# A change to a kernel

A Trainium2 kernel in Tile. Each change is traced through the code before it is run; then its result is given, and at the end why.

## The inputs

From the reference program:

~~~python
D_MODEL = 1024
BATCH = 1
SEQ = 1024
DEPTH = 2
CHUNK = 64
N_AB = (DEPTH + 1) // 2
N_C = DEPTH // 2
RMS_EPS = 1e-6
RG_WIDTH = D_MODEL
RG_BLOCKS = 16
RG_BLOCK = RG_WIDTH // RG_BLOCKS
RG_CONV = 4
RG_C = 8.0
HG_HEADS = 8
HG_DK = D_MODEL // HG_HEADS
HG_DV = D_MODEL // HG_HEADS
HG_KW = HG_HEADS * HG_DK
HG_VW = HG_HEADS * HG_DV
AB_SPLITS = (RG_WIDTH, RG_WIDTH, HG_KW, HG_KW, HG_VW, HG_VW)
AB_IN = sum(AB_SPLITS)
AB_OUT = RG_WIDTH + HG_VW
RW_HEAD = 64
RW_HEADS = D_MODEL // RW_HEAD
RW_WIDTH = RW_HEADS * RW_HEAD
RW_DECAY_LORA = 64
RW_AAA_LORA = 64
RW_GN_EPS = 64e-5
kernel_name = "hybrid_rglru_hgrn2_rwkv7_trunk"
_first_inputs = setup_inputs
_narrow_inputs = setup_inputs
~~~

The reference program's inputs, by name, type and shape:

~~~text
x: float32 [1, 1024, 1024]
pre_norm: float32 [2, 1024]
post_norm: float32 [2, 1024]
ab_w_in: float32 [1, 1024, 6144]
ab_w_out: float32 [1, 2048, 1024]
rg_conv_w: float32 [1, 4, 1024]
rg_conv_b: float32 [1, 1024]
rg_w_a: float32 [1, 16, 64, 64]
rg_b_a: float32 [1, 1024]
rg_w_x: float32 [1, 16, 64, 64]
rg_b_x: float32 [1, 1024]
rg_lambda: float32 [1, 1024]
hg_lower_bounds: float32 [3, 1024]
hg_out_norm: float32 [1, 128]
rw_mu: float32 [1, 6, 1024]
rw_w_in: float32 [1, 4, 1024, 1024]
rw_w_out: float32 [1, 1024, 1024]
rw_w0: float32 [1, 1024]
rw_w1: float32 [1, 1024, 64]
rw_w2: float32 [1, 64, 1024]
rw_a0: float32 [1, 1024]
rw_a1: float32 [1, 1024, 64]
rw_a2: float32 [1, 64, 1024]
rw_k_k: float32 [1, 1024]
rw_k_a: float32 [1, 1024]
rw_r_k: float32 [1, 16, 64]
rw_ln_w: float32 [1, 1024]
rw_ln_b: float32 [1, 1024]
~~~

## The kernel

This version passes the check below. Parts that the changes do not touch are left out, as marked.

~~~python
from contextlib import ExitStack
import concourse.bass as bass
import concourse.tile as tile
from concourse import mybir
from concourse.masks import make_identity
F32 = mybir.dt.float32
F32R = mybir.dt.float32r
U8 = mybir.dt.uint8
AF = mybir.ActivationFunctionType
ALU = mybir.AluOpType
AX = mybir.AxisListType
PSUM = bass.MemoryType.PSUM
DRAM = bass.MemoryType.DRAM
P = 128
S = 1024
D = 1024
KT = D // P
HALF = 512
EPS = 1e-6
GN_EPS = 64e-5
# ... lines 21 to 32 left out
class Net:
    def __init__(self, tc, ctx, a, out):
        self.tc, self.nc, self.ctx, self.a, self.out = tc, tc.nc, ctx, a, out
        self.const = ctx.enter_context(tc.tile_pool(name="const", bufs=1))
        self.dram = ctx.enter_context(tc.tile_pool(name="dram", bufs=1, space=DRAM))
# ... lines 38 to 47 left out
        self.mgd = [self.dram.tile([P, S], F32, name=f"mgd{k}") for k in range(2 * KT)]
        self.x1d = self.dram.tile([S, D], F32, name="x1d")
    def run(self, until=9):
# ... lines 51 to 60 left out
        self.rd = self.dram.tile([KT, P, S], F32, name="rd")
# ... lines 62 to 68 left out
    def pool(self, name, bufs, **kw):
        return self.tc.tile_pool(name=name, bufs=bufs, reuse_waits="tile", **kw)
    def consts(self):
        nc, c = self.nc, self.const
        self.ident = c.tile([P, P], F32, name="ident")
        make_identity(nc, self.ident)
# ... lines 75 to 83 left out
    def mask_from(self, pool, tmp, name, shape, conds):
        nc = self.nc
        n = 1
        for s in shape:
# ... lines 88 to 91 left out
        if len(shape) == 2:
            view = m.rearrange("p (a b) -> p a b", b=shape[1])
        for pat, base, cm in conds:
            nc.gpsimd.affine_select(out=view, in_=view, pattern=pat, compare_op=ALU.is_ge, fill=0.0,
                                    base=base, channel_multiplier=cm)
# ... lines 97 to 102 left out
    def load_unit(self, first=False):
        nc, i = self.nc, self.order.pop(0)
        parts = []
        for h in range(2):
# ... lines 107 to 109 left out
            nc.scalar.copy(hi, w)
# ... lines 111 to 114 left out
    def unit(self):
        if not self.queue:
            self.queue.append(self.load_unit())
        w = self.queue.pop(0)
# ... lines 119 to 121 left out
    def split(self, x, hi, lo, eng=None):
        self.nc.scalar.copy(hi, x)
# ... lines 124 to 126 left out
        ps = self.psd.tile([P, HALF], F32, name="mm")
# ... lines 128 to 146 left out
        ps = self.dps()[:, 0:256]
# ... lines 148 to 156 left out
    def rstd(self, pool, ss, n, scale, eps):
        nc = self.nc
        r = pool.tile([P, n], F32, name="rstd")
        nc.gpsimd.tensor_scalar(r, ss, scale, eps, ALU.mult, ALU.add)
        nc.gpsimd.tensor_tensor(r, r, self.mhalf[:, 0:n], ALU.pow)
        return r
    def rstd2(self, pool, ss, n, scale, eps):
        nc = self.nc
        v, r, t = (pool.tile([P, n], F32, name=f"{k}{n}") for k in ("rv", "rr", "rt"))
        nc.vector.tensor_scalar(v, ss, scale, eps, ALU.mult, ALU.add)
        nc.scalar.activation(r, v, AF.Sqrt)
        nc.vector.reciprocal(r, r)
        nc.vector.tensor_mul(t, r, r)
        nc.vector.scalar_tensor_tensor(t, t, -0.5, v, ALU.mult, ALU.mult)
        nc.vector.scalar_tensor_tensor(r, t, 1.5, r, ALU.add, ALU.mult)
        return r
    def norm_rows(self, pool, x, sq):
# ... lines 174 to 176 left out
        return self.rstd(pool, ss, 1, 1.0 / D, EPS)
    def layer0(self):
        tc, nc, a = self.tc, self.nc, self.a
        with ExitStack() as cx:
            uh, ul = ([[self.mx.tile([P, HALF], F32R, name=f"x{n}{th}") for _ in range(KT)] for th in range(2)] for n in "hl")
            rgk = cx.enter_context(self.pool("rgk", 1))
            with ExitStack() as c2:
                c = c2.enter_context(self.pool("hgc", 1))
                big = c2.enter_context(self.pool("hgbig", 3))
                trees = []
                dense = self.hgrn_dense(c, big, uh, ul, trees)
                with ExitStack() as c3:
                    xp = c3.enter_context(self.pool("xp", 2))
                    self.warm(xp, 30)
                    gain = xp.tile([P, D], F32, name="gain", bufs=1)
                    xs = []
                    for tt in range(8):
                        x = xp.tile([P, D], F32, name="x", bufs=8)
                        nc.sync.dma_start(out=x, in_=a["x"][tt * P:(tt + 1) * P, :])
                        xs.append(x)
                        if tt == 0:
                            nc.sync.dma_start(out=gain, in_=a["rows"][2:3, :].broadcast_to([P, D]))
                            self.queue.append(self.load_unit(True))
                    for tt, x in enumerate(xs):
                        sq = xp.tile([P, D], F32, name="sq")
# ... lines 202 to 204 left out
                        for kh in range(2):
                            ps = self.pss.tile([P, 4, P], F32, name="sm")
                            for q in range(4):
                                k = kh * 4 + q
                                nc.tensor.transpose(ps[:, q, :], x[:, k * P:(k + 1) * P], self.ident)
# ... lines 210 to 218 left out
                for _ in dense:
# ... lines 220 to 222 left out
                for e2 in range(2):
                    for th in range(2):
                        d = self.dense_t2(w, e2, uh, ul, th)
                        for _ in range(2):
# ... lines 227 to 237 left out
    def warm(self, pool, n):
# ... lines 239 to 241 left out
        ps = self.pss.tile([P, HALF], F32, name="sm")
        self.tc.cur_priority += 100000
        for _ in range(n):
            nc.tensor.matmul(ps, lhsT=z[:, 0:P], rhs=z, start=True, stop=True)
        self.tc.cur_priority -= 100000
    def hgrn_consts(self, c, hp):
# ... lines 248 to 265 left out
        H = [slice(0, 64), slice(64, 128)]
        for h in H:
            nc.vector.tensor_copy(diag[h], m[h, h].rearrange("p (o n) -> p o n", o=1).broadcast_to([64, 4, 64]))
        lev = self.lev = {}
        for b, g, s in ((1, 2, 0), (2, 2, 0), (2, 4, 0), (2, 4, 1), (8, 2, 0), (8, 4, 0), (8, 4, 1)):
# ... lines 271 to 274 left out
            for i, h in enumerate(H):
                nc.vector.tensor_copy(k[h], m[h, 32 * i:32 * i + 32].rearrange("p (o n) -> p o n", o=1)
                                      .broadcast_to([64, 4, 32]))
    def hgrn_dense(self, c, big, uh, ul, trees):
        nc = self.nc
        self.gates, self.slot = set(), 0
        for j in range(4):
            V, G = ([big.tile([P, 4, 256], F32, name=name, bufs=n) for _ in range(2)] for name, n in (("V", 3), ("G", 2)))
            def vpiece(w, tt):
                nc.vector.tensor_copy(V[tt // 4][:, tt % 4, :], self.dense_n(w, uh, ul, tt))
                if tt % 4 == 3:
                    self.gates.add((j, tt // 4, "v"))
            def gpiece(w, tt):
# ... lines 288 to 290 left out
                nc.vector.tensor_mul(G[tt // 4][:, tt % 4, :], ps, sg)
# ... lines 292 to 300 left out
            for th in range(2):
                for hd in range(2):
                    pq = yield from self.dense_t2(w, hd, uh, ul, th)
                    sg = hp.tile([P, HALF], F32, name="sgq")
                    nc.scalar.activation(sg, pq, AF.Sigmoid)
                    Q[th, hd] = hp.tile([P, 896], F32, name="QA", bufs=4)
                    nc.vector.tensor_mul(Q[th, hd][:, 0:768].rearrange("p (n s) -> p n s", s=3)[:, :, 0:2],
                                         pq.rearrange("p (n s) -> p n s", s=2), sg.rearrange("p (n s) -> p n s", s=2))
            w, st = self.unit(), [None, None]
            for th in range(2):
                tr = []
                for hd in range(2):
# ... lines 313 to 321 left out
                    tr.append((Q[th, hd], F, K, V[th][:, :, vs], G[th][:, :, vs], KT + hh))
# ... lines 323 to 340 left out
    def hgrn_half(self, hp, stp, th, j, tr, st, diag, lev):
        nc = self.nc
        ST, tot, QS = [], [], []
        H = [slice(0, 64), slice(64, 128)]
        def scores(i, rhs, w, n, b):
            ps = self.pss.tile([P, 4, 96 // n * w], F32, name="sm")
            K = tr[i][2]
            for c in range(4):
                for h in range(2):
                    o = 2 * c + h
                    out = ps[H[h], c].rearrange("p (n s) -> p n s", s=w * b)[:, :, 0:n * b]
                    nc.tensor.matmul(out, lhsT=K[:, o * 64:o * 64 + 64], rhs=rhs(o), start=True, stop=True)
            return ps
        def put(i, ps, w, b, g, s, mask, dst, src):
            for h in range(2):
                d = ST[i][H[h], :, H[h]].rearrange("p c (n g b) -> p c n g b", g=g, b=b)[:, :, :, dst, :]
                m = mask[H[h]].rearrange("p c (n g b) -> p c n g b", g=d.shape[3], b=b)
                x = ps[H[h]].rearrange("p c (n g b) -> p c n g b", g=w, b=b)[:, :, :, src, :]
                nc.vector.copy_predicated(d, m, x)
        bc = lambda x, *shape: x.broadcast_to([P, *shape])
        keys = lambda K, b: K.rearrange("p (n two b) -> p n two b", two=2, b=b)
        def wider(i, b, pool):
# ... lines 363 to 365 left out
            (nc.gpsimd if pool else nc.vector).tensor_mul(Kw[:, :, 0, :], Kw[:, :, 0, :], bc(tv[:, :, 1:2], N, b))
# ... lines 367 to 369 left out
        for i, (Q, F, K, V, G, row) in enumerate(tr):
# ... lines 371 to 379 left out
            nc.vector.tensor_mul(QB.rearrange("p (n s b) -> p n s b", s=7, b=2)[:, :, 0:7:2, :].rearrange("p n s b -> p n s b"),
                                 q[:, :, 0:3:2].rearrange("p (n s) b -> p n s b", s=4),
                                 f[:, :, 0:1].broadcast_to([P, 256, 2]).rearrange("p (n s) b -> p n s b", s=4))
# ... lines 383 to 386 left out
        for b in (2, 8):
            n = P // b
            for i, (Q, F, K, V, G, row) in enumerate(tr):
# ... lines 390 to 392 left out
                nc.vector.tensor_mul(x[:, :, 5, :], x[:, :, 6, :], bc(t[:, :, 2:3], n, b))
                nc.vector.tensor_mul(x[:, :, 1:4:2, :], x[:, :, 4:6, :], bc(t1, n, 2, b))
# ... lines 395 to 399 left out
                if b == 2:
# ... lines 401 to 403 left out
                    t0 = bc(t[:, :, 0:1], n, b).rearrange("p (n s) b -> p n s b", s=4)
                    QS[i] = Q
                else:
# ... lines 407 to 409 left out
                    t0 = bc(t[:, :, 0:1], n, b)
                    QS[i] = F
                nc.scalar.copy(y(0), v(0))
# ... lines 413 to 417 left out
        for b in (32, 64):
            for i, (Q, F, K, V, G, row) in enumerate(tr):
                Q = QS[i]
                ps = self.pss.tile([P, 4, 64], F32, name="sm")
                if b == 64:
# ... lines 423 to 425 left out
                    nc.scalar.copy(ST[i][0:64, :, 64:128], ps[0:64])
                else:
# ... lines 428 to 432 left out
                    for h in range(2):
                        o = 64 * h
                        nc.scalar.copy(ST[i][o:o + 32, :, o + 32:o + 64], ps[o:o + 32, :, 0:32])
            for i, (Q, F, K, V, G, row) in enumerate(tr):
                tl = tot[i].rearrange("p (n two) -> p n two", two=2)[:, :, 0:1]
                Qw = keys(QS[i], b)
                nc.vector.tensor_mul(Qw[:, :, 1, :], Qw[:, :, 1, :], bc(tl, 256 // b, b))
# ... lines 440 to 443 left out
        for Q, F, K, V, G, row in tr:
            ps = self.pss.tile([P, 4, P], F32, name="sm")
            for c in range(4):
                nc.tensor.transpose(ps[:, c, :], K[:, c * P:(c + 1) * P], self.ident)
            KN.append(hp.tile([P, 4, P], F32, name="KN"))
            nc.scalar.copy(KN[-1], ps)
# ... lines 450 to 452 left out
        for i, (Q, F, K, V, G, row) in enumerate(tr):
            pz = self.pss.tile([P, 4, P], F32, name="sm")
            for c in range(4):
                nc.tensor.matmul(pz[:, c, :], lhsT=KN[i][:, c, :], rhs=V[:, c, :], start=True, stop=True)
# ... lines 457 to 470 left out
        for i, (Q, F, K, V, G, row) in enumerate(tr):
            po.append(self.pss.tile([P, 4, P], F32, name="sm"))
            for c in range(4):
                s = prev[i][c]
                nc.tensor.matmul(po[i][:, c, :], lhsT=ST[i][:, c, :], rhs=V[:, c, :], start=True, stop=(s is None))
# ... lines 476 to 483 left out
            r = self.rstd(hp, ms, 4, 1.0 / P, EPS)
            OG.append(sq)
            for c in range(4):
                nc.vector.scalar_tensor_tensor(sq[:, c, :], po[i][:, c, :], r[:, c:c + 1], G[:, c, :],
                                               ALU.mult, ALU.mult)
            yield
        for i, (Q, F, K, V, G, row) in enumerate(tr):
            ps = self.pss.tile([P, 4, P], F32, name="sm")
            for c in range(4):
                nc.tensor.transpose(ps[:, c, :], OG[i][:, c, :], self.ident)
# ... lines 494 to 497 left out
    def gate_consts(self, c, tmp):
        nc = self.nc
        raws = [tmp.tile([P, KT // 2, P], F32, name="gates", tag="KN") for _ in range(2)]
        self.gh = c.tile([P, KT, 2, P], F32R, name="gh")
        self.gl = c.tile([P, KT, P], F32R, name="gl")
        for h in range(2):
            r, r2 = slice(64 * h, 64 * h + 64), slice(64 - 64 * h, 128 - 64 * h)
            for i, raw in enumerate(raws):
                es = slice(4 * i, 4 * i + 4)
                for nm, q in (("rg_w_a", r), ("rg_w_x", r2)):
                    nc.sync.dma_start(out=raw[r, :, q],
                                      in_=self.a[nm].rearrange("(e two) i j -> two i e j", two=2)[h, :, es])
                nc.gpsimd.tensor_copy(self.gh[r, es, h], raw[r])
                nc.gpsimd.tensor_copy(self.gh[r2, es, h], raw[r])
                nc.gpsimd.tensor_sub(self.gl[r, es], raw[r], self.gh[r, es, h].bitcast(F32))
    def rglru(self, cx, uh, ul):
# ... lines 514 to 544 left out
        for j in range(4):
            wx = self.unit() if j else None
            inst = []
            for e2 in range(2):
                e = 2 * j + e2
                XP = rp.tile([P, 4 + S], F32, name="XP", bufs=2)
                nc.gpsimd.memset(XP[:, 0:4], 0.0)
                for th in range(2):
                    ps = self.dense_t(wx, e2, uh, ul, th) if j else self.first.pop(0)
                    nc.scalar.copy(XP[:, 4 + th * HALF:4 + (th + 1) * HALF], ps)
# ... lines 555 to 583 left out
            for i, (e, th, xc, gr) in enumerate(inst):
                T = TT[:, i]
# ... lines 586 to 599 left out
    def out0(self, cx):
# ... lines 601 to 606 left out
        post = rp.tile([P, D], F32, name="post", bufs=1)
        nc.sync.dma_start(out=post, in_=a["rows"][0:1, :].broadcast_to([P, D]))
        finish, early = iter(()), iter(())
        for th in range(2):
            mh, ml = {}, {}
            for gi, kg in enumerate(order):
                for k in range(kg * 4, kg * 4 + 4):
                    if th == 0:
                        m = up.tile([P, 1 + S], F32, name="ut")[:, 0:HALF]
# ... lines 616 to 622 left out
            if th == 0:
                self.ut = [up.tile([P, 1 + S], F32, name="ut") for _ in range(KT)]
                for k in range(KT):
                    nc.vector.memset(self.ut[k][:, 0:1], 0.0)
            Y = [rp.tile([P, D], F32, name="Y", bufs=4) for _ in range(4)]
            ss = rp.tile([P, 4, 2], F32, name="ss4", bufs=2)
            for dh in range(2):
                ps = [self.pss.tile([P, HALF], F32, name="sm") if dh else self.psd.tile([P, HALF], F32, name="mm") for _ in range(4)]
                for gi, kg in enumerate(order):
# ... lines 632 to 635 left out
                    for i, (k4, t4) in enumerate(steps):
# ... lines 637 to 644 left out
                        if last:
# ... lines 646 to 648 left out
                            nc.vector.tensor_mul(Y[t4][:, ds], ps[t4], post[:, ds])
                            if dh == 1:
                                if t4 == 0:
                                    finish = self.finish(rp, th, Y, ss)
# ... lines 653 to 665 left out
        for j in range(2):
            for e2 in range(2):
                for _ in self.receptance(self.rw[j], j, 0, e2):
                    for _ in range(1 if j == 0 else 2):
                        next(finish, None)
                    next(lora, None)
        for _ in finish:
            next(lora, None)
        for _ in lora:
            pass
        for _ in range(KT):
            next(r1)
    def finish(self, rp, th, Y, ss):
        nc, a = self.nc, self.a
        for t4 in range(4):
            tt = th * 4 + t4
            y = Y[t4]
            s1 = rp.tile([P, 1], F32, name="s1", bufs=2)
            nc.gpsimd.tensor_add(s1, ss[:, t4, 0:1], ss[:, t4, 1:2])
            r = self.rstd(rp, s1, 1, 1.0 / D, EPS)
# ... lines 686 to 694 left out
            s1 = rp.tile([P, 1], F32, name="s1", bufs=2)
            nc.gpsimd.tensor_add(s1, s2[:, 0:1], s2[:, 1:2])
            r = self.rstd(rp, s1, 1, 1.0 / D, EPS)
            nc.vector.tensor_scalar(y, y, r, None, ALU.mult)
            yield
        for k in range(KT):
            ps = self.pss.tile([P, HALF], F32, name="sm")
            for t4 in range(4):
                nc.tensor.transpose(ps[:, t4 * P:(t4 + 1) * P], Y[t4][:, k * P:(k + 1) * P], self.ident)
# ... lines 704 to 706 left out
    def receptance(self, w, j, th, e2):
        ps = yield from self.dense_t2(w, e2, *self.rmix, th)
        o = self.mt.tile([P, HALF], F32, name="r", tag=self.rt[0], bufs=self.rt[1])
        self.nc.scalar.copy(o, ps)
# ... lines 711 to 729 left out
    def mixes(self, mp, p, th, eng=None):
        hi = [mp.tile([P, HALF], F32R, name=f"xh{th}") for _ in range(KT)]
        lo = [mp.tile([P, HALF], F32R, name=f"xl{th}") for _ in range(KT)]
# ... lines 733 to 737 left out
    def lora_consts(self):
# ... lines 739 to 741 left out
        with ExitStack() as cx:
# ... lines 743 to 745 left out
            for i in range(2):
                cols = slice(64 * i, 64 * i + 64)
                mu = self.vec[:, VIDX[f"mu{4 + i}"]:VIDX[f"mu{4 + i}"] + KT].rearrange("p (k o) -> p k o", o=1)
                nc.gpsimd.tensor_mul(s[:, :, cols], u[:, :, cols], mu.broadcast_to([P, KT, 64]))
# ... lines 750 to 753 left out
    def lora(self, th):
        nc = self.nc
        sl, o = slice(th * HALF, (th + 1) * HALF), 1 + th * HALF
        ps = self.pss.tile([P, HALF], F32, name="sm")
# ... lines 758 to 768 left out
        nc.scalar.copy(out[64:128], ps[64:128, :])
        if th:
            self.lora_parts(1, out)
    def lora_parts(self, th, x):
        sl = slice(th * HALF, (th + 1) * HALF)
        for i in range(2):
            r, r2 = slice(64 * i, 64 * i + 64), slice(64 - 64 * i, 128 - 64 * i)
            hi = self.LT[i][r, sl]
            self.nc.scalar.copy(hi, x[r])
            self.nc.vector.tensor_sub(self.LT[i][r2, sl], x[r], hi.bitcast(F32))
    def layer1_consts(self):
        nc, c = self.nc, self.const
        self.egc = c.tile([P, 16, KT], F32, name="egc")
# ... lines 782 to 791 left out
    def layer1_proj(self):
        tc, nc, a = self.tc, self.nc, self.a
        dt = lambda n, s: self.dram.tile(s, F32, name=n)
        self.ard = dt("ard", [16, P, KT, P])
# ... lines 796 to 800 left out
        self.vd = dt("vd", [S, 2, D])
        self.gd = dt("gd", [S, D])
        both = lambda x, y: ((x[0], y[0]), (x[1], y[1]))
        with ExitStack() as cx:
            mp = self.mx
            with ExitStack() as c2:
                lp = c2.enter_context(self.pool("lora", 1))
                self.l2h = [lp.tile([P, D], F32R, name=f"l2h{i}") for i in range(2)]
                self.l2l = lp.tile([P, D], F32R, name="l2l")
                self.LT = [lp.tile([P, S], F32R, name=f"LT{i}") for i in range(2)]
                with ExitStack() as c3:
                    self.mt, self.rt = c3.enter_context(self.pool("mt", 2)), ("r", 2)
                    self.zero_blocks(self.mt)
                    l2 = self.mt.tile([P, D], F32, name="l2", bufs=1)
# ... lines 815 to 821 left out
                    for j in range(2):
                        for e2 in range(2):
                            for _ in self.receptance(self.rw[j], j, 1, e2):
                                pass
                    for _ in self.lora(1):
                        pass
                    k0 = self.mix_parts(mp, 1, 0)
                    for j in (2, 3):
                        w = self.unit()
                        for th in range(2):
                            for e2 in range(2):
                                for _ in self.receptance(w, j, th, e2):
                                    if (j, th) == (3, 1):
                                        next(k0, None), next(k0, None)
                    for _ in k0:
# ... lines 837 to 880 left out
                        if i < 4:
                            next(v1, None)
            self.chain_phase(cx, mp, vg, 32 - 6)
    def pieces(self, piece, hi, lo):
        for a in (0, 2):
            w = {}
            for th in range(2):
                for j in (a, a + 1):
                    if th == 0:
                        w[j] = self.unit()
                    for tt in range(4 * th, 4 * th + 4):
                        piece(w[j], hi, lo, j, tt)
                        yield
    def vpiece(self, w, hi, lo, j, tt):
        nc = self.nc
        ps = self.dense_n(w, hi, lo, tt)
        rs, cs = slice(tt * P, (tt + 1) * P), slice(j * 256, (j + 1) * 256)
        vo = self.mt.tile([P, 2, 256], F32, name="vg", tag=self.vgt, bufs=self.vgb)
        o, vb = vo[:, 0], vo[:, 1]
        nc.scalar.copy(o, ps)
        for g in range(4):
            gs = slice(g * 64, (g + 1) * 64)
            nc.scalar.mul(vb[:, gs], ps[:, gs], self.bon[:, tt, j // 2, (j % 2) * 4 + g:(j % 2) * 4 + g + 1])
        nc.sync.dma_start(out=self.vd[rs, :, cs], in_=vo)
    def gpiece(self, w, hi, lo, j, tt):
        nc = self.nc
        ps = self.dense_n(w, hi, lo, tt)
        rs, cs = slice(tt * P, (tt + 1) * P), slice(j * 256, (j + 1) * 256)
        o = self.mt.tile([P, 2, 256], F32, name="vg", tag=self.vgt, bufs=self.vgb)[:, 0]
        nc.scalar.activation(o, ps, AF.Sigmoid)
        nc.vector.tensor_mul(o, ps, o)
        nc.sync.dma_start(out=self.gd[rs, cs], in_=o)
    def chain_phase(self, cx, mp, vg, n):
        nc, a = self.nc, self.a
        both = lambda x, y: ((x[0], y[0]), (x[1], y[1]))
        self.mp = mp
        self.psb = cx.enter_context(self.pool("psb", 1, space=PSUM))
        self.nd = 0
        def dps():
            self.nd += 1
            return self.bank("pd" if self.nd % 2 else "pe")
        self.dps = dps
        self.big = big = cx.enter_context(self.pool("cb", 1))
        self.cc = [cx.enter_context(self.pool("cc0", 1))]
        self.mt, self.vgb, self.vgt = cx.enter_context(self.pool("mt2", 2)), 3, "vg"
        self.mixt = "mix"
        self.im = cx.enter_context(self.pool("im", 2))
        ivx = ExitStack()
        self.iv = ivx.enter_context(self.pool("iv", 2))
# ... lines 930 to 936 stand in the diff
            self.background(2)
            if i >= n - 8:
# ... lines 939 to 946 stand in the diff
        def output():
            for tt in range(8):
                yield from self.project(tt)
        self.fill = self.pieces(self.gpiece, *both(g0.parts, g1.parts))
        for ch in range(16):
            gr = iter(())
            if ch == 8:
                while self.solves:
                    self.background(8)
                ivx.close()
                self.gp = cx.enter_context(self.pool("gp", 2))
                self.output_consts()
                self.W = {}
            if ch == 9:
                self.turn(0)
                self.turn(1)
                for _ in self.fill:
                    pass
                self.fill = output()
            if 0 < ch < 15:
                self.values(ch + 1)
                gr = self.gram(ch + 1)
            steps = self.chain(ch)
            for i in range(5):
                with self.tc.high_priority(offset=100) if ch >= 14 else ExitStack():
                    if next(steps, True) is not None:
                        break
                self.background(2)
                if ch == 0 and i < 2:
                    for _ in range(4):
                        next(g1)
                if ch == 0 and i == 1:
                    self.u1ctx.close()
                    self.cc.append(cx.enter_context(self.pool("cc1", 1, side="right")))
                    self.values(1)
                    gr = self.gram(1)
                with self.tc.high_priority(offset=100) if ch >= 14 else ExitStack():
                    next(gr, None)
                if i < 3 or ch % 2 == 0 or ch > 8:
                    next(self.fill, None)
                if ch == 8 and i < 2:
                    self.norm(i)
                if ch == 8:
                    self.output_weight(0, i)
                if ch == 9 and i < 2:
                    self.output_weight(1, 2 * i)
                    self.output_weight(1, 2 * i + 1)
            for _ in gr:
                pass
# ... lines 996 to 998 left out
        for _ in self.fill:
            pass
    def background(self, n):
        for _ in range(n):
            if not self.solves:
                break
            if next(self.solves[0], True) is not None:
                self.solves.pop(0)
# ... lines 1007 to 1010 left out
        for _ in range(2):
            if self.merges and next(self.merges[0], True) is not None:
                self.merges.pop(0)
                break
    def solve_pairs(self, i):
        for _ in zip(self.invert(i), self.invert(i + 1)):
# ... lines 1017 to 1027 left out
    def prep(self, kp, e, th, pk):
# ... lines 1029 to 1032 left out
        es = slice(e * P, (e + 1) * P)
# ... lines 1034 to 1036 left out
        nc.tensor.matmul(pw, lhsT=self.l2h[0][:, es], rhs=LT[0][:, sl], start=True, stop=False)
        nc.tensor.matmul(pw, lhsT=self.l2l[0:64, es], rhs=LT[0][0:64, sl], start=False, stop=True)
        pa = self.pss.tile([P, HALF], F32, name="l")
        nc.tensor.matmul(pa, lhsT=self.l2h[1][:, es], rhs=LT[1][:, sl], start=True, stop=False)
        nc.tensor.matmul(pa, lhsT=self.l2l[64:128, es], rhs=LT[1][64:128, sl], start=False, stop=True)
        SG, IC = t("SG"), t("IC")
        nc.scalar.activation(SG, pw, AF.Tanh, scale=0.5, bias=self.hw0[:, e:e + 1])
        nc.scalar.activation(IC, pa, AF.Tanh, scale=0.5, bias=self.ha0[:, e:e + 1])
# ... lines 1045 to 1056 left out
        AR = kp.tile([P, 8, P], F32, name="AR", bufs=2)
        nc.gpsimd.tensor_mul(AR[:, :, 64:128], c3(R), E1[:, :, 1:65])
        nc.gpsimd.tensor_copy(self.egc[:, cs, e], E1[:, :, 64])
# ... lines 1060 to 1069 left out
        nc.vector.scalar_tensor_tensor(AR[:, :, 0:64], c3(KK), -1.0, E1[:, :, 0:64], ALU.mult, ALU.mult)
# ... lines 1071 to 1076 left out
        ps = self.pss.tile([P, 8, 64], F32, name="s")
        for c in range(8):
            for h in range(2):
                hs = slice(64 * h, 64 * h + 64)
                nc.tensor.matmul(ps[hs, c, :], lhsT=c3(BT)[hs, c, :], rhs=AR[hs, c, 0:64], start=True, stop=True)
# ... lines 1082 to 1084 left out
        nc.scalar.copy(AB, ps)
        nc.sync.dma_start(out=self.ard[cs, :, e, :].rearrange("c p t -> p c t"), in_=AR)
        for x, o in ((BT, (0, 64)), (KTt, (64, 0))):
            for h in range(2):
                hs = slice(64 * h, 64 * h + 64)
                nc.sync.dma_start(out=self.bkd[cs, hs, e, o[h]:o[h] + 64].rearrange("c p t -> p c t"), in_=c3(x)[hs])
        for h in range(2):
            nc.sync.dma_start(out=self.abf[cs, 8 * h + e].rearrange("c s t -> s c t"), in_=AB[64 * h:64 * h + 64])
    def head_sums(self, kp, e, th, i, x):
# ... lines 1094 to 1097 left out
        for p in (hi, lo):
            nc.tensor.matmul(self.nb, lhsT=self.sel[:, c:c + 64], rhs=p,
                             start=((th, e, i) == (0, 0, 0) and p is hi), stop=((th, e, i) == (1, KT - 1, 1) and p is lo),
                             skip_group_check=True)
    def norms(self, kp):
        nc = self.nc
        T = kp.tile([64, HALF], F32, name="SQ", bufs=1)
        nc.scalar.copy(T, self.nb)
        ps = self.pss.tile([P, 4, 32], F32, name="s")
        for q in range(4):
            nc.tensor.transpose(ps[:, q, :], T[32:64, q * P:(q + 1) * P], self.ident[32:64, 32:64])
        for th in range(2):
            nc.scalar.copy(self.bon[:, 4 * th:4 * th + 4], ps[:, :, 16 * th:16 * th + 16].rearrange("p q (h e) -> p q h e", e=KT))
        D = T[0:32]
        nc.vector.reciprocal(D, D)
        nc.vector.tensor_scalar(D, D, 1e24, 0.5, ALU.min, ALU.mult)
        for th in range(2):
            for ci in range(8):
                nc.sync.dma_start(out=self.ddd[ci, :, 4 * th:4 * th + 4, :],
                                  in_=D[16 * th:16 * th + 16].rearrange("p (a c t) -> p a c t", c=8, t=16)[:, :, ci, :])
    def invert_consts(self):
# ... lines 1119 to 1122 left out
        self.D = iv.tile([P, 8, 16], F32, name="D", bufs=1)
        nc.sync.dma_start(out=self.D, in_=self.ddd.rearrange("c h a t -> (c h) a t"))
# ... lines 1125 to 1130 left out
    def invert(self, g):
        nc, iv = self.nc, self.iv
        BL = iv.tile([P, 2, 256], F32, name="BL")
        for q in range(2):
            for c in range(2):
                for i in range(4):
                    src = self.abf[4 * g + 2 * q + c, :, 16 * i:16 * i + 16, 16 * i:16 * i + 16]
                    o = 64 * c + 16 * i
                    nc.sync.dma_start(out=BL[o:o + 16, q, :].rearrange("p (s t) -> p s t", t=16), in_=src)
        YP = iv.tile([P, 2, 256], F32, name="YP")
        nc.gpsimd.memset(YP, 0.0)
        for q in range(2):
            D = self.D[:, 2 * g + q:2 * g + q + 1, :].broadcast_to([P, 16, 16])
            B3 = BL[:, q, :].rearrange("p (s t) -> p s t", t=16)
            nc.gpsimd.tensor_mul(B3, B3, D)
            nc.gpsimd.memset(BL[:, q, 0:256:17], 1.0)
            nc.gpsimd.tensor_copy(YP[:, q, 0:256:17], self.D[:, 2 * g + q, :])
# ... lines 1148 to 1165 left out
    def merge(self, ch):
# ... lines 1167 to 1170 left out
        for h in range(2):
            hs, es = slice(64 * h, 64 * h + 64), slice(8 * h, 8 * h + 8)
            nc.sync.dma_start(out=W[hs], in_=self.wd[ch][es].rearrange("e r t -> r e t"))
            for i in range(2):
                o = 32 * i
                nc.sync.dma_start(out=A1[64 * h + o:64 * h + o + 16, :, o + 16:o + 32],
                                  in_=self.abf[ch, es, o:o + 16, o + 16:o + 32].rearrange("e r t -> r e t"))
            nc.sync.dma_start(out=A12[64 * h:64 * h + 32], in_=self.abf[ch, es, 0:32, 32:64].rearrange("e r t -> r e t"))
        yield
        H = [slice(0, 64), slice(64, 128)]
        X = self.im.tile([P, KT, 64], F32, name="X16", bufs=1)
        nc.vector.transpose(X.rearrange("p e t -> p (e t)"), W.rearrange("p e t -> p (e t)"))
        yield
        ps = self.bank("pi").rearrange("p (e t) -> p e t", t=64)
        for e in range(KT):
            for h in range(2):
                nc.tensor.matmul(ps[H[h], e, :], lhsT=A1[H[h], e, :], rhs=X[H[h], e, :], start=True, stop=True)
        F = X
        nc.scalar.copy(F, ps)
        yield
        ps = self.bank("pi").rearrange("p (e t) -> p e t", t=64)
        for e in range(KT):
            for h in range(2):
                nc.tensor.matmul(ps[H[h], e, :], lhsT=F[H[h], e, :], rhs=W[H[h], e, :], start=True, stop=True)
        for g in range(4):
            r, c = slice(32 * g, 32 * g + 16), slice(32 * (g % 2) + 16, 32 * (g % 2) + 32)
            nc.scalar.copy(W[r, :, c], ps[r, :, c])
        yield
        X1 = X.rearrange("p e t -> p (e t)")[:, 0:256].rearrange("p (e t) -> p e t", t=32)
        nc.vector.transpose(X1.rearrange("p e t -> p (e t)"), W[:, :, 0:32])
        yield
        F = A12
        ps = self.bank("pi").rearrange("p (e t) -> p e t", t=64)
        for e in range(KT):
            for h in range(2):
                r, r2 = slice(64 * h, 64 * h + 32), slice(64 * h + 32, 64 * h + 64)
                nc.tensor.matmul(ps[r2, e, 0:32], lhsT=A12[r, e, :], rhs=X1[r, e, :], start=True, stop=True)
        for h in range(2):
            r2 = slice(64 * h + 32, 64 * h + 64)
            nc.scalar.copy(F[r2], ps[r2, :, 0:32])
        yield
        ps = self.bank("pi").rearrange("p (e t) -> p e t", t=64)
        for e in range(KT):
            for h in range(2):
                r, r2 = slice(64 * h, 64 * h + 32), slice(64 * h + 32, 64 * h + 64)
                nc.tensor.matmul(ps[r, e, 0:32], lhsT=F[r2, e, :], rhs=W[r2, e, 32:64], start=True, stop=True)
        for h in range(2):
            r = slice(64 * h, 64 * h + 32)
            nc.scalar.copy(W[r, :, 32:64], ps[r, :, 0:32])
        nc.sync.dma_start(out=self.ytd[ch], in_=W.rearrange("p e t -> p (e t)"))
        self.done.add(ch)
# ... lines 1222 to 1235 stand in the diff
        for i in range(2):
            r = self.gp.tile([P, HALF], F32, name=f"ln{i}", bufs=1)
            for h in range(2):
                nc.sync.dma_start(out=r[64 * h:64 * h + 64], in_=a["ln"][i, h:h + 1, :].broadcast_to([64, HALF]))
            rows.append(r)
# ... lines 1241 to 1257 stand in the diff
        YT = self.YTc[ch] = self.cc[ch % 2].tile([P, KT, 64], F32, name="YTc")
# ... lines 1259 to 1336 stand in the diff
        yield
    def norm(self, ch):
        nc, gp = self.nc, self.gp
        g3 = lambda x: x.rearrange("p (g v) -> p g v", v=64)
        bc = lambda x: x.rearrange("p (g o) -> p g o", o=1).broadcast_to([P, KT, 64])
        y = self.last
        if ch < 15:
            y = gp.tile([P, HALF], F32, name="yn")
            nc.sync.dma_start(out=y, in_=self.yd[ch])
        V = gp.tile([P, HALF], F32, name="V1")
        G = gp.tile([P, HALF], F32, name="G1")
        for h in range(2):
            hs = slice(64 * h, 64 * h + 64)
            src = (slice(ch * 64, (ch + 1) * 64), slice(h * HALF, (h + 1) * HALF))
            nc.sync.dma_start(out=V[hs], in_=self.vd[src[0], 1, src[1]])
            nc.sync.dma_start(out=G[hs], in_=self.gd[src])
        nc.gpsimd.tensor_add(V, V, self.lnb)
        nc.gpsimd.tensor_mul(V, V, G)
        nc.gpsimd.tensor_mul(G, G, self.lnw)
        m = gp.tile([P, KT], F32, name="m8")
        nc.vector.tensor_reduce(m, g3(y), AX.X, ALU.add)
        nc.vector.scalar_tensor_tensor(g3(y), bc(m), -1.0 / 64, g3(y), ALU.mult, ALU.add)
        sq = gp.tile([P, HALF], F32, name="sq2", bufs=1)
        nc.scalar.activation(sq, y, AF.Square)
# ... lines 1361 to 1367 stand in the diff
    def turn(self, ch):
        nc, y, p = self.nc, self.Y.pop(ch), ch % 2
        if p == 0:
            self.yh = self.wp.tile([P, KT, P], F32R, name="yh", tag="wh")
            self.yl = self.wp.tile([P, KT, P], F32R, name="yl", tag="wl")
        ps = self.bank("pq" if ch < 12 else "pe")
        for q in range(4):
            nc.tensor.transpose(ps[:, q * P:(q + 1) * P], y[:, q * P:(q + 1) * P], self.ident)
        T = slice(64 * p, 64 * p + 64)
        self.split(ps.rearrange("p (k t) -> p k t", t=64), self.yh[:, :, T], self.yl[:, :, T])
    def project(self, tt):
        nc, gp = self.nc, self.gp
        sl = slice(tt * P, (tt + 1) * P)
        yh, yl = self.yh, self.yl
        ss = gp.tile([P, 2], F32, name="ss2")
        o = self.wp.tile([P, D], F32, name="o", tag="wh")
        x1 = self.wp.tile([P, D], F32, name="x1", tag="wl")
        nc.sync.dma_start(out=x1, in_=self.x1d[sl, :])
        for dh in range(2):
            ds = slice(dh * HALF, (dh + 1) * HALF)
            po = self.bank("po")
            for k in range(KT):
                h, l = self.W[k, dh]
                nc.tensor.matmul(po, lhsT=yh[:, k, :], rhs=h, start=(k == 0), stop=False)
                nc.tensor.matmul(po, lhsT=yh[:, k, :], rhs=l, start=False, stop=False)
                nc.tensor.matmul(po, lhsT=yl[:, k, :], rhs=h, start=False, stop=(k == KT - 1))
                if k == 3:
                    if tt < 7 and (tt, dh) != (6, 1):
                        self.norm(2 * tt + 2 + dh)
                    if tt < 7 and dh == 1:
                        self.turn(2 * tt + 2)
                    yield
            nc.scalar.activation(o[:, ds], po, AF.Square, accum_out=ss[:, dh:dh + 1])
            nc.vector.tensor_mul(o[:, ds], po, self.post[:, ds])
            if dh == 0:
# ... lines 1403 to 1409 stand in the diff
            nc.sync.dma_start(out=self.out[sl, ds], in_=x1[:, ds])
        if tt < 6:
            self.turn(2 * tt + 3)
        yield
def pack(inputs):
    import numpy as np
    f = {k: np.asarray(v) for k, v in inputs.items()}
    w_in = f["ab_w_in"][0].reshape(KT, P, 24, 256).transpose(2, 1, 0, 3).reshape(24, P, 2048)
    w_out0 = f["ab_w_out"][0].reshape(4, 4, P, 2, 512).transpose(0, 3, 2, 1, 4).reshape(8, P, 2048)
    rw = f["rw_w_in"][0]
    vg = rw[2:].reshape(2, D, KT, 2, 64).transpose(0, 1, 3, 2, 4).reshape(2, D, D)
    rw = np.concatenate([rw[:2], vg], axis=0)
    rw = rw.reshape(4, KT, P, 4, 256).transpose(0, 3, 2, 1, 4).reshape(16, P, 2048)
    w_out1 = f["rw_w_out"][0].reshape(4, 2, 2, 64, D).transpose(0, 2, 1, 3, 4).reshape(D, D)
    w_out1 = w_out1.reshape(2, 4, P, 2, 512).transpose(0, 3, 2, 1, 4).reshape(4, P, 2048)
    W = np.concatenate([w_in, w_out0, rw, w_out1], axis=0)
    src = {"pre0": f["pre_norm"][0], "pre1": f["pre_norm"][1], "cb": f["rg_conv_b"][0], "ba": f["rg_b_a"][0],
           "bx": f["rg_b_x"][0], "lam": f["rg_lambda"][0], "w0": f["rw_w0"][0], "a0": f["rw_a0"][0],
           "kk": f["rw_k_k"][0], "ka": f["rw_k_a"][0], "rk": f["rw_r_k"][0].reshape(-1)}
    for i in range(4):
        src[f"cw{i}"] = f["rg_conv_w"][0, i]
    for i in range(3):
        src[f"lb{i}"] = f["hg_lower_bounds"][i]
    for i in range(6):
        src[f"mu{i}"] = f["rw_mu"][0, i]
    vec = np.stack([src[n].reshape(KT, P) for n in VECS]).reshape(NV, P).T
    lora1 = np.concatenate([f["rw_w1"][0], f["rw_a1"][0]], axis=1).reshape(KT, P, P).transpose(1, 0, 2)
    lora2 = np.concatenate([f["rw_w2"][0], f["rw_a2"][0]], axis=0)
    rows = np.concatenate([f["post_norm"], f["pre_norm"][:1]])
    ln = np.stack([f["rw_ln_w"][0], f["rw_ln_b"][0]]).reshape(2, KT, 2, 64).transpose(0, 2, 1, 3).reshape(2, 2, HALF)
    arrays = {"x": f["x"][0], "W": W, "vec": vec, "gnorm": f["hg_out_norm"][0].reshape(P, 1),
              "rg_w_a": f["rg_w_a"][0], "rg_w_x": f["rg_w_x"][0], "lora1": lora1, "lora2": lora2, "rows": rows, "ln": ln}
    return {k: np.ascontiguousarray(v) for k, v in arrays.items()}
def kernel(**inputs):
    import concourse.bacc as bacc
    from concourse.bass_utils import run_bass_kernel_spmd
    nc = bacc.Bacc("TRN2", target_bir_lowering=False, num_devices=1)
    packed = pack(inputs)
    arrays, aps = {}, {}
    for name, arr in packed.items():
        arrays["in_" + name] = arr
        aps[name] = nc.dram_tensor("in_" + name, arr.shape, mybir.dt.from_np(arr.dtype), kind="ExternalInput").ap()
    out = nc.dram_tensor("out_0", (S, D), F32, kind="ExternalOutput").ap()
    with tile.TileContext(nc, schedule_with_timeline_sim=True) as tc:
        with ExitStack() as ctx:
            Net(tc, ctx, aps, out).run()
    r = run_bass_kernel_spmd(nc, [arrays], core_ids=[0])
    return r.results[0]["out_0"].reshape(1, S, D)
~~~

## The check

Each version is built for the chip and then run in the instruction-level simulator with its race detector on. The run must end, and the outputs must be finite and agree with the reference within bounds. A version can fail by a data race, a semaphore race, a deadlock, NaN or inf, wrong values, a read of memory that it has not written, or a refusal by the build. The simulator fills memory that was never written with NaN and refuses most reads of bytes that still belong to an earlier tile. Tile gives a tile its slot at its first write; tiles of one tag take their slots in the order in which the code first writes them, while other ready work may be reordered; a deadlock over slots is found when the kernel is built.

## Change 1, to the kernel above

~~~diff
--- before.py
+++ after.py
@@ -930,7 +930,7 @@
         self.invert_consts()
         self.merges, self.loaded, self.done = [], [], set()
         self.solves = [self.solve_pairs(i) for i in (0, 2)]
-        self.SV, self.YTc, self.G, self.Y, self.yd = {}, {}, {}, {}, [self.dram.tile([P, HALF], F32, name=f"yd{i}") for i in range(16)]
+        self.V, self.YTc, self.G, self.Y, self.yd = {}, {}, {}, {}, [self.dram.tile([P, HALF], F32, name=f"yd{i}") for i in range(16)]
         g0, g1 = (self.mix_parts(mp, 3, th, nc.gpsimd) for th in range(2))
         for i in range(n):
             next(vg)
@@ -939,8 +939,6 @@
                 next(g0)
         self.chain_consts()
         self.values(0)
-        nc.gpsimd.memset(self.SV[0][0:64, 0], 0.0)
-        nc.gpsimd.memset(self.SV[0][64:128, 1], 0.0)
         for _ in self.gram(0):
             pass
         self.dps = lambda: self.bank("po")
@@ -1222,14 +1220,17 @@
     def chain_consts(self):
         nc, big = self.nc, self.big
         gm = big.tile([P, P], F32, name="gm")
-        for lo_, base in ((0, 0), (64, 64)):
-            m = big.tile([P, P], F32, name="mask_g", tag="BS")
+        rm = big.tile([P, 64], F32, name="rm")
+        for lo_, base, step in ((0, 0, -1), (64, 63, 1)):
+            m = big.tile([P, P], F32, name="mask_g")
             mv = m.rearrange("p (a b) -> p a b", b=64)
             nc.gpsimd.memset(m, 1.0)
-            nc.gpsimd.affine_select(out=mv, in_=mv, pattern=[[1, 2], [1, 64]], compare_op=ALU.is_ge, fill=0.0,
-                                    base=base - 1, channel_multiplier=-1)
+            nc.gpsimd.affine_select(out=mv, in_=mv, pattern=[[step, 2], [1, 64]], compare_op=ALU.is_ge, fill=0.0,
+                                    base=base, channel_multiplier=-1)
             nc.vector.tensor_copy(gm[lo_:lo_ + 64, :], m[lo_:lo_ + 64, :])
-        self.gm = gm
+            nc.vector.tensor_copy(rm[lo_:lo_ + 64, :], m[lo_:lo_ + 64, lo_:lo_ + 64])
+        self.gm, self.rm = gm, rm
+        self.S = big.tile([P, KT, 64], F32, name="S")
     def output_consts(self):
         nc, a = self.nc, self.a
         rows = []
@@ -1241,17 +1242,17 @@
         self.lnw, self.lnb = rows
         self.post = self.gp.tile([P, D], F32, name="post1", bufs=1)
         nc.sync.dma_start(out=self.post, in_=a["rows"][1:2, :].broadcast_to([P, D]))
-    BANKS = {"pg": ("g", 2), "pt": ("t", 1), "pq": ("t", 1), "pi": ("t", 1), "pc": ("c", 2), "py": ("y", 1),
+    BANKS = {"pg": ("g", 2), "pt": ("t", 1), "pq": ("t", 1), "pi": ("t", 1), "pc": ("c", 1), "py": ("y", 2),
              "po": ("o", 2), "pd": ("o", 2), "pe": ("g", 2)}
     def bank(self, name):
         tag, n = self.BANKS[name]
         return self.psb.tile([P, HALF], F32, name=name, tag=tag, bufs=n)
     def values(self, ch):
         nc = self.nc
-        SV = self.SV[ch] = self.cc[ch % 2].tile([P, 2, KT, 64], F32, name="SV")
+        V = self.V[ch] = self.cc[ch % 2].tile([P, KT, 64], F32, name="V")
         for h in range(2):
             o = 64 - 64 * h
-            nc.sync.dma_start(out=SV[o:o + 64, h].rearrange("p e v -> p (e v)"),
+            nc.sync.dma_start(out=V[o:o + 64].rearrange("p e v -> p (e v)"),
                               in_=self.vd[ch * 64:(ch + 1) * 64, 0, h * HALF:(h + 1) * HALF])
         while ch not in self.done:
             self.background(8)
@@ -1259,78 +1260,88 @@
         nc.sync.dma_start(out=YT.rearrange("p e t -> p (e t)"), in_=self.ytd[ch])
     def gram(self, ch):
         nc = self.nc
-        GM = self.cc[ch % 2].tile([P, 2, KT, P], F32, name="GM")
-        for h in range(2):
-            hs = slice(64 * h, 64 * h + 64)
-            nc.sync.dma_start(out=GM[hs, h], in_=self.ard[ch, hs])
+        H = [slice(0, 64), slice(64, 128)]
+        AR = self.cc[ch % 2].tile([P, KT, P], F32, name="AR")
+        nc.sync.dma_start(out=AR[H[0]], in_=self.ard[ch, H[0]])
+        for x in range(2):
+            nc.sync.dma_start(out=AR[H[1], :, H[1 - x]], in_=self.ard[ch, H[1], :, H[x]])
         BK = self.big.tile([P, KT, P], F32, name="BK")
         nc.sync.dma_start(out=BK, in_=self.bkd[ch])
+        KG = self.cc[ch % 2].tile([P, KT, P], F32, name="KG")
         RB = self.cc[ch % 2].tile([P, KT, 64], F32, name="RB")
-        bc = lambda x, n: x.rearrange("p (o t) -> p o t", o=1).broadcast_to([n, 4, x.shape[-1]])
+        bc = lambda x, n: x.rearrange("p (o t) -> p o t", o=1).broadcast_to([P, n, x.shape[-1]])
         yield
         for eg in range(2):
-            ps = [self.bank("pg").rearrange("p (q t) -> p q t", t=P) for _ in range(2)]
+            es = slice(eg * 4, eg * 4 + 4)
+            ps = self.bank("pg").rearrange("p (q t) -> p q t", t=P)
             for q in range(4):
                 for h in range(2):
-                    hs = slice(64 * h, 64 * h + 64)
-                    nc.tensor.matmul(ps[h][:, q, :], lhsT=BK[hs, eg * 4 + q, :], rhs=GM[hs, h, eg * 4 + q, :],
+                    e = eg * 4 + q
+                    nc.tensor.matmul(ps[H[1 - h], q, :], lhsT=BK[H[h], e, H[1 - h]], rhs=AR[H[h], e, :],
                                      start=True, stop=True)
+            nc.vector.tensor_mul(KG[:, es, :], ps, bc(self.gm, 4))
+        yield
+        ps = self.bank("pg").rearrange("p (e t) -> p e t", t=64)
+        for e in range(KT):
             for h in range(2):
-                es = slice(eg * 4, eg * 4 + 4)
-                b, k = slice(64 * h, 64 * h + 64), slice(64 - 64 * h, 128 - 64 * h)
-                nc.vector.tensor_mul(GM[k, h, es, :], ps[h][k], bc(self.gm[k, :], 64))
-                nc.vector.tensor_mul(RB[b, es, :], ps[h][b, :, 64:128], bc(self.gm[b, 64:128], 64))
-            yield
-        BS = self.big.tile([P, KT, P], F32, name="BS", tag="BS")
-        eg_ = self.egc[:, ch, :].rearrange("p (e o) -> p e o", o=1).broadcast_to([P, KT, P])
-        nc.gpsimd.tensor_mul(BS, BK, eg_)
-        NK = self.cc[ch % 2].tile([P, KT, P], F32, name="NK")
-        for eg in range(2):
-            ps = self.bank("pt").rearrange("p (q t) -> p q t", t=P)
-            for q in range(4):
-                nc.tensor.transpose(ps[:, q, :], BS[:, eg * 4 + q, :], self.ident)
-            nc.scalar.copy(NK[:, eg * 4:eg * 4 + 4, :], ps)
-        self.G[ch] = GM, RB, NK
+                nc.tensor.matmul(ps[H[h], e, :], lhsT=BK[H[h], e, H[h]], rhs=AR[H[h], e, H[1 - h]],
+                                 start=True, stop=True)
+        nc.vector.tensor_mul(RB, ps, bc(self.rm, KT))
+        yield
+        NK = None
+        if ch < 15:
+            NK = self.cc[ch % 2].tile([P, KT, P], F32, name="NK")
+            for eg in range(2):
+                ps = self.bank("pt").rearrange("p (q t) -> p q t", t=P)
+                for q in range(4):
+                    nc.tensor.transpose(ps[:, q, :], BK[:, eg * 4 + q, :], self.ident)
+                nc.scalar.copy(NK[:, eg * 4:eg * 4 + 4, :], ps)
+        self.G[ch] = AR, KG, RB, NK
     def chain(self, ch):
         nc = self.nc
-        GM, RB, NK = self.G.pop(ch)
-        SV, YT = self.SV.pop(ch), self.YTc.pop(ch)
+        AR, KG, RB, NK = self.G.pop(ch)
+        V, YT, S = self.V.pop(ch), self.YTc.pop(ch), self.S
         H = [slice(0, 64), slice(64, 128)]
         eh = [(e, h) for e in range(KT) for h in range(2)]
         pv = lambda ps: ps.rearrange("p (e v) -> p e v", v=64)
-        ps = pv(self.bank("pc"))
+        pa = [pv(self.bank("py")) for _ in range(2)]
         for e, h in eh:
-            nc.tensor.matmul(ps[H[h], e, :], lhsT=GM[:, h, e, 0:64], rhs=SV[:, h, e, :], start=True, stop=True)
+            nc.tensor.matmul(pa[h][:, e, :], lhsT=KG[H[1 - h], e, :], rhs=V[H[1 - h], e, :], start=(e == 0), stop=False,
+                             skip_group_check=True)
+        if ch:
+            for e, h in eh:
+                nc.tensor.matmul(pa[h][:, e, :], lhsT=AR[H[h], e, :], rhs=S[H[h], e, :], start=False, stop=False,
+                                 skip_group_check=True)
         B = self.cc[ch % 2].tile([P, KT, 64], F32, name="B")
-        nc.scalar.copy(B, ps)
-        py = pv(self.bank("py"))
-        for e, h in eh:
-            nc.tensor.matmul(py[H[h], e, :], lhsT=GM[:, h, e, 64:128], rhs=SV[:, h, e, :], start=(e == 0), stop=False,
-                             skip_group_check=True)
-        if ch < 15:
-            se = self.cc[ch % 2].tile([P, KT, 64], F32, name="se")
-            for h in range(2):
-                eg = self.egc[H[h], ch, :].rearrange("p (e o) -> p e o", o=1).broadcast_to([64, KT, 64])
-                nc.gpsimd.tensor_mul(se[H[h]], SV[H[h], h], eg)
+        for h in range(2):
+            nc.scalar.copy(B[H[h]], pa[h][H[h]])
         yield
         ps = pv(self.bank("pc"))
         for e, h in eh:
             nc.tensor.matmul(ps[H[h], e, :], lhsT=YT[H[h], e, :], rhs=B[H[h], e, :], start=True, stop=True)
-        for h in range(2):
-            (nc.scalar.copy if h else nc.vector.tensor_copy)(SV[H[h], h], ps[H[h]])
+        U = self.big.tile([P, KT, 64], F32, name="U")
+        nc.scalar.copy(U, ps)
         yield
         if ch < 15:
             ps = pv(self.bank("pc"))
             for e, h in eh:
-                nc.tensor.matmul(ps[H[h], e, :], lhsT=NK[:, e, H[h]], rhs=SV[:, h, e, :], start=True, stop=True)
-            for h in range(2):
-                nc.vector.tensor_add(self.SV[ch + 1][H[h], h], ps[H[h]], se[H[h]])
+                nc.tensor.matmul(ps[H[h], e, :], lhsT=NK[H[1 - h], e, H[h]], rhs=V[H[1 - h], e, :], start=(e == 0), stop=False,
+                                 skip_group_check=True)
+            for e, h in eh:
+                nc.tensor.matmul(ps[H[h], e, :], lhsT=NK[H[h], e, H[h]], rhs=U[H[h], e, :], start=False, stop=(e == KT - 1),
+                                 skip_group_check=True)
+            if ch:
+                nc.vector.tensor_add(S, ps, S)
+            eg = self.egc[:, ch, :].rearrange("p (e o) -> p e o", o=1).broadcast_to([P, KT, 64])
+            nc.vector.tensor_mul(S, S if ch else ps, eg)
         yield
         for e, h in eh:
-            nc.tensor.matmul(py[H[h], e, :], lhsT=RB[H[h], e, :], rhs=SV[H[h], h, e, :], start=False, stop=(e == KT - 1),
+            nc.tensor.matmul(pa[h][H[1 - h], e, :], lhsT=RB[H[h], e, :], rhs=U[H[h], e, :], start=False, stop=(e == KT - 1),
                              skip_group_check=True)
-        y = self.cc[ch % 2].tile([P, HALF], F32, name="B")
-        nc.scalar.copy(y, py.rearrange("p e v -> p (e v)"))
+        y = self.cc[ch % 2].tile([P, KT, 64], F32, name="y")
+        for h in range(2):
+            nc.scalar.copy(y[H[h]], pa[h][H[1 - h]])
+        y = y.rearrange("p e v -> p (e v)")
         if ch < 15:
             nc.sync.dma_start(out=self.yd[ch], in_=y)
         self.last = y
@@ -1361,7 +1372,7 @@
         va = gp.tile([P, KT], F32, name="va")
         nc.vector.tensor_reduce(va, g3(sq), AX.X, ALU.add)
         nc.vector.tensor_mul(y, y, G)
-        r = self.rstd2(gp, va, KT, 1.0 / 64, GN_EPS)
+        r = self.rstd(gp, va, KT, 1.0 / 64, GN_EPS)
         nc.vector.tensor_mul(g3(y), g3(y), bc(r))
         nc.vector.tensor_add(y, y, V)
         self.Y[ch] = y
@@ -1403,7 +1414,7 @@
                 yield
         s1 = gp.tile([P, 1], F32, name="s1")
         nc.vector.tensor_add(s1, ss[:, 0:1], ss[:, 1:2])
-        r = self.rstd2(gp, s1, 1, 1.0 / D, EPS)
+        r = self.rstd(gp, s1, 1, 1.0 / D, EPS)
         for dh in range(2):
             ds = slice(dh * HALF, (dh + 1) * HALF)
             nc.vector.scalar_tensor_tensor(x1[:, ds], o[:, ds], r, x1[:, ds], ALU.mult, ALU.add)
~~~

### Trace

1. Hunks in order.
- `chain_phase`: dict `SV` becomes `V`; the two memsets of `SV[0]` go.
- `chain_consts`: new mask steps and bases, new `rm` [P,64], persistent `S` [P,8,64]; `mask_g` leaves tag "BS".
- `BANKS`: tag "c" goes from 2 slots to 1, tag "y" from 1 to 2.
- `values`: `V` [P,8,64]; head half h lands on partitions `o = 64 - 64*h`.
- `gram`: `AR` (column halves swapped on H[1]), `KG`, `RB`; matmuls with K=64 into "pg"; `NK` is the transpose of unscaled `BK`, for ch < 15.
- `chain`: `pa[0..1]` on "py", `U` in `big`, state update into "pc", `y` under its own tag.
- `norm`, `project`: `rstd2` becomes `rstd` on GpSimd.

2. PSUM count. Before: g2+t1+c2+y1+o2 = 8 banks. After: g2+t1+c1+y2+o2 = 8. Could "c" with one slot deadlock? The first `ps` is released by `nc.scalar.copy(U, ps)`; the second waits on that copy and needs `U` anyway. Both "py" tiles of chain(ch) are released by the `y` copies before chain(ch+1) first writes. No cycle shows.

3. SBUF per `cc` pool, per partition. Old: SV 4 + GM 8 + RB 2 + NK 4 + B 2 + se 2 = 22 KiB besides YTc. New: V 2 + AR 4 + KG 4 + RB 2 + NK 4 + B 2 + y 2 = 20 KiB. In `big`, BS (4 KiB) goes; `mask_g` 0.5, `rm` 0.25, S 2, U 2 arrive. Net shrinkage over two `cc` pools.

4. Is `S` read before it is written? The `AR`·`S` matmuls and `tensor_add(S, ps, S)` sit under `if ch:`. At ch=0, `tensor_mul(S, S if ch else ps, eg)` writes all of `S` from `ps`. At ch=15 `S` is only read and `NK = None` is never indexed, since its use is under `if ch < 15`. The removed memsets served only the old state half.

5. Masks. lo_=0: value `-a + b - p >= 0`, so block a=0 is b >= p, block a=1 is b > p. lo_=64, p = 64+s: `63 + a + b - p = a + b - s - 1`, so a=0 is strict, a=1 inclusive. `KG[H[0]]` comes from h=1, whose `AR` columns are swapped to (R, A): inclusive then strict, as required. `KG[H[1]]` comes from h=0, columns (A, R): strict then inclusive. `rm` takes block 0 for lo_=0 and block 1 for lo_=64, inclusive on both. The masks match the layout.

6. Layout of the products. `bkd` holds BT at columns `o[h]` = (0, 64) and KTt at (64, 0), so `BK[H[h], e, H[1-h]]` is K and `BK[H[h], e, H[h]]` is B. `AR[H[h], e, H[1-h]]` is R for both h. `pa[h]` rows H[h] carry the A part (copied to `B`), rows H[1-h] the R part (accumulated with `RB`·`U`, copied to `y`). For the state, `NK[H[1-h], e, H[h]]` is K transposed, beside `V[H[1-h]]`; `NK[H[h], e, H[h]]` is B transposed, beside `U[H[h]]`. Old: `(BK*eg)^T·SV + S*eg`; new: `(ps + S)*eg`, with `eg` indexed by the same k partition. The algebra agrees.

7. Written-bits in `pa[h]`. `start=(e == 0)` with M=128 clears the bank on all four quadrants; e=1..7 overwrite disjoint columns; later matmuls with `start=False` add. In the state `ps`, e=0,h=0 clears quadrants 0-1 and e=0,h=1 quadrants 2-3; the second loop adds. The bit sequence gives the right sums if the writes are ordered.

8. Row tiles. The Trainium skill, TensorE: Matmul & The Clock Gate, states that the row position of a tile is where `lhsT`/`rhs` start in SBUF, and that matmuls on different row groups run concurrently, starting about 4 ns apart, while starting and ending in program order. The Trainium skill, PSUM — Partial Sum Buffer, states that two TensorE writes from different row tiles of one tiling mode into one bank × quadrant collide, that software must synchronise them, and that different quadrants of one bank run clean. Tile gives two TensorE instructions queue order only. So each accumulation must be checked for a change of row tile within one quadrant.

9. `gram`. `ps[H[1-h], q, :]`: h=0 is row tile 0 into quadrants 2-3, h=1 row tile 64 into quadrants 0-1. Each quadrant sees one row tile. The `RB` matmuls pair row tile H[h] with quadrants H[h]. Both hold.

10. State update in "pc". First loop: `lhsT=NK[H[1 - h], e, H[h]], rhs=V[H[1 - h], e, :]` into `ps[H[h], e, :]`. Its last matmul (e=7, h=1) is row tile 0 into quadrants 2-3; (7,0) is row tile 64 into quadrants 0-1. Second loop: `lhsT=NK[H[h], e, H[h]], rhs=U[H[h], e, :]`: (0,0) is row tile 0 into quadrants 0-1, (0,1) row tile 64 into quadrants 2-3. Each quadrant changes row tile within one bank. Does a wait separate them? The second loop waits on `nc.scalar.copy(U, ps)`. The first loop waits for the single "c" slot, which that same copy releases. After that copy both loops are ready and issue back to back; no semaphore links a first-loop completion to a second-loop start. The old code used K=128 (`NK[:, e, H[h]]`), one matmul per output. This unsynchronised pair arises at ch=0 and on every ch < 15.

11. `pa[h]`. First loop writes `pa[0]` from row tile 64 (`KG[H[1]]`), all four quadrants; the `if ch:` loop writes `pa[0]` from row tile 0 (`AR[H[0]]`). (7,0) of the first loop and (0,0) of the second are two instructions apart. The wait on `S` orders the second loop after VectorE's update of the previous chunk, not after the first loop's completion. The same conflict, from ch=1. The final `RB` loop waits on `U`, which descends from the `B` copies of `pa`, so it is ordered.

12. `rstd` on GpSimd. `va` and `s1` are SBUF tiles; `n` is 8 and 1. The width of `self.mhalf` is in lines left out; the printed calls use at most 4, so the slice `0:8` cannot be settled here. New VectorE ops read one PSUM input each, and their SBUF inputs (`S`, `eg`; `gm`, `rm`) start at partition 0.

13. Weighing. Layout, masks, written-bits, first writes and slots close. The fault that remains is step 10: writes to one PSUM bank × quadrant from two row tiles with only queue order between them, met first in chain(0), then step 11 from chain(1). It is structural on every schedule. The unseen width of `mhalf` could bring a build refusal earlier, but the printed lines do not show it. The forecast is a PSUM bank conflict reported as a data race.

Verdict before the run: it fails with a data race (chance of passing: 24 in 100).

### Result

The version failed with a data race.

~~~text
PsumBankConflict: PSUM bank conflict (core 0): PE WRITE(pc_13743) and the earlier PE WRITE(pc_13743) both use PSUM bank 7, partitions 0-31, and nothing orders them: the earlier instruction is PE instruction #7391 and engine PE is only synchronized with PE instructions through #7350. PSUM collision: two Tensor Engine matmuls from different row tiles (stationary operands at SBUF partitions 64 and 0, tiling mode 64x64) write the same PSUM bank quadrant (partitions 0-63 and 0-63) without ordering. The PE array runs different row tiles of one tiling mode concurrently; on trn2 this is NRT error 1004 (PSUM_COLLISION) at 4 or more fp32 columns per matmul and silently wrong sums at 1-2 columns.
Prior Instruction I-13758 :  PE Matmult out=[dt.float32@pc_13743_set+448:[[512, 64], [1, 64]]] in=[dt.float32@V_13427_set+33216:[[512, 64], [1, 64]], dt.float32@NK_13478_set+66432:[[1024, 64], [1, 64]]] start_tensor_calc=False stop_tensor_calc=False tile_size=(64, 64) tile_position=(64, 0) 
Current Instruction I-13760 :  PE Matmult out=[dt.float32@pc_13743_set:[[512, 64], [1, 64]]] in=[dt.float32@U_13624_set:[[512, 64], [1, 64]], dt.float32@NK_13478_set:[[1024, 64], [1, 64]]] start_tensor_calc=False stop_tensor_calc=False tile_size=(64, 64) tile_position=(0, 0) 
~~~

## Trying a fix

Step 10 found this fault: in `pc_13743`, the `V`·`NK` matmul I-13758 at `tile_position=(64, 0)` and the `U`·`NK` matmul I-13760 at `(0, 0)` share bank 7, partitions 0-31, with no wait between. Step 11's `pa[h]` pair is the same slip. Both need a synchronised read between the row tiles.

~~~diff
--- before.py
+++ after.py
@@ -1309,9 +1309,11 @@
             nc.tensor.matmul(pa[h][:, e, :], lhsT=KG[H[1 - h], e, :], rhs=V[H[1 - h], e, :], start=(e == 0), stop=False,
                              skip_group_check=True)
+        B = self.cc[ch % 2].tile([P, KT, 64], F32, name="B")
         if ch:
+            for h in range(2):
+                nc.scalar.copy(B[H[h]], pa[h][H[h]])
             for e, h in eh:
                 nc.tensor.matmul(pa[h][:, e, :], lhsT=AR[H[h], e, :], rhs=S[H[h], e, :], start=False, stop=False,
                                  skip_group_check=True)
-        B = self.cc[ch % 2].tile([P, KT, 64], F32, name="B")
         for h in range(2):
             nc.scalar.copy(B[H[h]], pa[h][H[h]])
@@ -1326,13 +1328,15 @@
             ps = pv(self.bank("pc"))
             for e, h in eh:
-                nc.tensor.matmul(ps[H[h], e, :], lhsT=NK[H[1 - h], e, H[h]], rhs=V[H[1 - h], e, :], start=(e == 0), stop=False,
-                                 skip_group_check=True)
-            for e, h in eh:
-                nc.tensor.matmul(ps[H[h], e, :], lhsT=NK[H[h], e, H[h]], rhs=U[H[h], e, :], start=False, stop=(e == KT - 1),
-                                 skip_group_check=True)
+                nc.tensor.matmul(ps[H[h], e, :], lhsT=NK[H[1 - h], e, H[h]], rhs=V[H[1 - h], e, :], start=True, stop=True)
             if ch:
                 nc.vector.tensor_add(S, ps, S)
+            else:
+                nc.vector.tensor_copy(S, ps)
+            ps = pv(self.bank("pc"))
+            for e, h in eh:
+                nc.tensor.matmul(ps[H[h], e, :], lhsT=NK[H[h], e, H[h]], rhs=U[H[h], e, :], start=True, stop=True)
+            nc.vector.tensor_add(S, ps, S)
             eg = self.egc[:, ch, :].rearrange("p (e o) -> p e o", o=1).broadcast_to([P, KT, 64])
-            nc.vector.tensor_mul(S, S if ch else ps, eg)
+            nc.vector.tensor_mul(S, S, eg)
         yield
         for e, h in eh:
~~~

The second `NK` loop must wait for VectorE to empty the single "pc" slot, and every `AR` matmul overlaps a ScalarE read that waited for the `KG` loop. Both row-tile changes gain a semaphore path. PSUM stays at 8 banks and SBUF is unchanged; the three "pc" tiles follow one another without a cycle. The early `B` copy is overwritten before use. The remaining risk is a hidden fault in layout or in left-out code that the first stop concealed. Chance of passing: 85 in 100.

The patched version passed the check.

The run confirms that the patched version builds, ends without a reported conflict and agrees with the reference; it was not run on a chip. The patch cures the fault: a VectorE read now separates the two `NK` loops, and a ScalarE read separates `KG` from `AR`. It gives up their overlap, and accumulation in PSUM across the `NK` loops. The early `B` copy serves order alone. The plan said that both places need a synchronised read; what they need is order between the row tiles, or separate banks, or one row tile for both loops, and a read is one way to get order. No run tested either hunk alone.

## Why change 1 failed

The rule stands in the message and in the Trainium skill, PSUM — Partial Sum Buffer: unordered TensorE writes from different row tiles of one tiling mode into one bank × quadrant collide. The AWS text quoted there is wider and names the whole bank. At 64 columns both sources give error 1004 on trn2, so a chip is harmed too.

Before the change, `lhsT=NK[:, e, H[h]]` with `rhs=SV[:, h, e, :]` contracted over all 128 partitions, one matmul per output.

The trace in hindsight. Step 10 decided it and holds. Step 11 holds as a reading of the code, but no run reported its conflict.

Step 12 is false in "read one PSUM input each": for ch ≥ 1, `tensor_mul(S, S if ch else ps, eg)` reads none, only `S` and `eg` in SBUF. The new `tensor_copy` into `rm` in `chain_consts` also reads no PSUM input. The step is false too in that the SBUF inputs "start at partition 0": for `lo_` = 64 that copy reads `m` from partition 64. Neither slip had an effect on the forecast.

Step 12 rested on left-out lines for `mhalf`; the build accepted `0:8`, which settles that doubt, as it does the slot question of step 2. The patched version keeps that slice and those slot counts.

Step 9 rested on step 8's "different quadrants of one bank run clean", which the skill measured for two different engines; for two row tiles on a chip it stays open.

To carry over. When matmuls use fewer than 128 partitions, as after a K=128 matmul is split into K=64 ones, list the operand start partition and the output bank × quadrant of each one. A change between row tiles of one tiling mode within one bank × quadrant needs a wait on the earlier matmul's completion or an explicit TensorE drain, or a bank for each row tile, whether or not the matmuls accumulate and even at disjoint columns.
